# A change to a kernel

A Trainium2 kernel in raw Bass. Each change is traced through the code before it is run; then its result is given, and at the end why.

## The inputs

From the reference program:

~~~python
D_MODEL = 1024
BATCH = 1
SEQ = 512
DEPTH = 1
ATTN_WIDTH = D_MODEL // 2
ATTN_HEAD_DIM = 64
ATTN_QK_DIM = ATTN_HEAD_DIM // 2
ATTN_HEADS = ATTN_WIDTH // ATTN_HEAD_DIM
POOL_WIDTH = D_MODEL // 4
POOL_WINDOWS = (2, 4, 8, 16)
POOL_GROUPS = len(POOL_WINDOWS)
POOL_GROUP_DIM = POOL_WIDTH // POOL_GROUPS
CONV_WIDTH = D_MODEL // 4
CONV_GROUPS = 4
CONV_K = 3
MIX_WIDTH = ATTN_WIDTH + POOL_WIDTH + CONV_WIDTH
IN_WIDTH = 3 * ATTN_WIDTH + POOL_WIDTH + 3 * CONV_WIDTH
D_FF = ((8 * D_MODEL // 3 + 255) // 256) * 256
Q_BLOCK = 128
EPS = 1e-6
N_MEM = 256
BLOCK = 128
FOX_HEADS = 8
FOX_HD = 64
SWA_HEADS = 8
SWA_KV_HEADS = 2
SWA_HD = 64
WINDOW = 128
MEM_HEADS = 4
MEM_HD = 128
N_BRANCH = 3
PEER_HEADS = 8
N_KEYS = 128
N_EXPERTS = N_KEYS * N_KEYS
PEER_QD = 256
PEER_TOPK = 16
PEER_CHUNK = 128
NEG_INF = -1e30
FOX_W = FOX_HEADS * FOX_HD
SWA_W = SWA_HEADS * SWA_HD
SWA_KV_W = SWA_KV_HEADS * SWA_HD
MEM_W = MEM_HEADS * MEM_HD
_drawn_inputs = setup_inputs
def setup_inputs(seed=0):
    out = dict(first_inputs(seed))
    for name, value in second_inputs(seed + 1).items():
        if name != "x":
            out[name + "_2"] = value
    return out
def setup_inputs(seed=0):
    import zlib
    import numpy as np
    out = dict(_drawn_inputs(seed))
    spreads = {}
    factors = {'lambda_q1': 8.0,
     'lambda_k1': 8.0,
     'lambda_q2': 5.238,
     'lambda_k2': 8.0,
     'norm1_g_2': 5.862,
     'b_gate_2': 8.0,
     'fox_q_g_2': 8.0,
     'fox_k_g_2': 8.0,
     'swa_q_g_2': 8.0,
     'swa_k_g_2': 8.0,
     'swa_sinks_2': 37.2,
     'mem_norm_g_2': 8.0,
     'mem_q_g_2': 8.0,
     'mem_k_g_2': 8.0,
     'norm2_g_2': 40.035}
    for name, (base, spread) in spreads.items():
        noise = np.random.default_rng([zlib.crc32(name.encode()), seed]).standard_normal(out[name].shape)
        drawn = base * np.exp(spread * noise) if base else spread * noise
        out[name] = jnp.asarray(drawn.astype(out[name].dtype))
    for name, factor in factors.items():
        out[name] = (out[name] * factor).astype(out[name].dtype)
    return out
~~~

## The kernel

This version passes the check below. Parts that the changes do not touch are left out, as marked.

~~~python
from contextlib import ExitStack
import concourse.bass as bass
from concourse import mybir
P = 128
T = 512
QT = T // P
D = 1024
KD = D // P
DFF = 2816
FT = DFF // P
FFN_GROUPS = (8, 8, 6)
HEADS = 8
# ... lines 13 to 15 left out
KEYS = 128
TOPK = 16
# ... lines 18 to 20 left out
SLAB = 2048
PARTS = 4
PART = SLAB // PARTS
N_ADA = 6 * D // 256
ADA_FIRST = 8
ADA_LATER_AT = 10
N_MID = 93
# ... lines 28 to 37 stand in the diff
I32 = mybir.dt.int32
ALU = mybir.AluOpType
ACT = mybir.ActivationFunctionType
AX = mybir.AxisListType.X
# ... lines 42 to 50 left out
TABLES = [("ident", 128), ("mean_all", 128), ("mean_64", 128), ("mean_128", 128), ("distance", 896),
          ("pool_recip", 1024), ("causal", 128), ("upto", 512), ("swa_distance", 256), ("swa_mask", 256), ("iota", 128),
          ("iota16", 16)]
TABLE_AT = {}
N_TABLE = 0
# ... lines 56 to 62 stand in the diff
        self.count = {}
# ... lines 64 to 72 stand in the diff
        def sem(name):
            return ctx.enter_context(nc.semaphore(name))
        X = sb("X", [P, KD, T])
        A_hi = sb("A_hi", [P, KD, T], F32R)
        A_lo = sb("A_lo", [P, KD, T], F32R)
        with nc.sbuf_tensor("B_plain", [P, KD, T], F32) as B_plain:
            pass
        B_hi = sb("B_hi", [P, KD, T], F32R)
        with nc.sbuf_tensor("B_lo_plain", [P, KD, T], F32) as B_lo_plain:
            pass
        B_lo = sb("B_lo", [P, KD, T], F32R)
        raw = sb("raw", [P, 2, SLAB])
        with nc.sbuf_tensor("W_plain", [P, 4, SLAB], F32) as W_plain:
            pass
# ... lines 87 to 92 stand in the diff
        mod = sb("mod", [P, 48])
        gs = sb("gs", [P, 2, KD])
        small = sb("small", [P, 56])
# ... lines 96 to 102 stand in the diff
                size *= n
            v = arena[:, start:start + size]
            if len(shape) == 2:
                v = v.rearrange("p (a b) -> p a b", b=shape[1])
            if len(shape) == 3:
                v = v.rearrange("p (a b c) -> p a b c", b=shape[1], c=shape[2])
            return v
        ident, mean_all, mean_64, mean_128 = (tab[:, i * P:(i + 1) * P] for i in range(4))
# ... lines 111 to 124 left out
        upto = at(16384, 512)
# ... lines 126 to 139 left out
        rest_a = at(7168, 2, KEYS)
        cand = at(7424, 2, 256)
        cand_rest = at(7936, 256)
        iota16 = at(8192, TOPK)
# ... lines 144 to 161 stand in the diff
        ada_times_c = sem("ada_times_c")
        zero_ready = sem("zero_ready")
        slab_half = sem("slab_half")
        slab_split = sem("slab_split")
        slab_used = sem("slab_used")
        const_loaded, table_loaded = sem("const_loaded"), sem("table_loaded")
        lin_ready = [sem(f"lin_ready{i}") for i in range(4)]
        lin_free = [sem(f"lin_free{i}") for i in range(4)]
        work_ready = [sem(f"work_ready{i}") for i in range(2)]
# ... lines 171 to 191 left out
        hot_ready, hot_used = sem("hot_ready"), sem("hot_used")
        g_copied, g_stored = sem("g_copied"), [sem("g_stored0"), sem("g_stored1")]
        pair_loaded = [sem("pair_loaded0"), sem("pair_loaded1")]
        gelu_stored = [sem("gelu_stored0"), sem("gelu_stored1")]
# ... lines 196 to 201 stand in the diff
            "ffn": (X, T, lambda k: gs[:, 1, k:k + 1], lambda k: mod[:, 24 + k:25 + k], "A"),
            "final": (X, T, lambda k: c_("g_final", k), None, None),
            "second": (X, T, lambda k: c_("g_norm1", k), None, "A"),
            "mem": (mem_t, MEM, lambda k: c_("g_mem", k), None, "B"),
# ... lines 206 to 253 left out
        def _(sp):
            base = N_ADA + N_MID + PAIRS
            sp.dma_start(c_row, cols_in[:, N_COLS:N_COLS + D]).then_inc(c_loaded, 16)
            for s in range(2):
                sp.dma_start(raw[:, s, :], stream[s, :, :]).then_inc(slab_loaded[s], 16)
            sp.dma_start(X[:, :, :], x_in.rearrange("(k p) t -> p k t", p=P)).then_inc(const_loaded, 16)
            for s in range(4):
                sp.dma_start(W_plain[:, s, :], stream[2 + s, :, :]).then_inc(ada_loaded[s], 16)
            def load_slab(n, place):
                sp.dma_start(raw[:, place, :], stream[n, :, :]).then_inc(slab_loaded[place], 16)
            for s in range(6, ADA_FIRST + 2):
                sp.wait_ge(ada_used, s - 5 if s < ADA_FIRST else s - 1)
                load_slab(s, s % 2)
            for s in range(2, ADA_LATER_AT):
                sp.wait_ge(slab_split, s - 1)
                load_slab(ADA_FIRST + s, s % 2)
            for s in range(ADA_FIRST, N_ADA + 2):
                if s < ADA_FIRST + 2:
                    sp.wait_ge(slab_split, ADA_LATER_AT - 1 + s - ADA_FIRST)
                else:
                    sp.wait_ge(ada_used, s - 1)
                load_slab(ADA_LATER_AT + s, s % 2)
            tail = (base - N_ADA) % 2
            with sp.Fori(N_ADA + ADA_LATER_AT + 2, base - tail - 1, 2) as s:
                for j in range(2):
                    sp.wait_ge(slab_split, s + (j - 1 - N_ADA))
                    sp.dma_start(raw[:, j, :], stream[s + j, :, :]).then_inc(slab_loaded[j], 16)
            for s in range(base - tail, base):
                sp.wait_ge(slab_split, s - 1 - N_ADA)
                sp.dma_start(raw[:, s % 2, :], stream[s, :, :]).then_inc(slab_loaded[s % 2], 16)
            def value_slab(s, j):
                slot = (base + j) % 2
                sp.wait_ge(slab_split, s + (j + base - N_ADA - 1))
                sp.dma_start(raw[:, slot, :], stream[s + (base + j), :, :]).then_inc(slab_loaded[slot], 16)
            def pair(s, j):
                if isinstance(s, int):
                    sp.wait_ge(g_stored[j], 8 * GB)
                    sp.wait_ge(g_stored[1 - j], 8 * GB)
# ... lines 292 to 298 stand in the diff
            for j in range(2):
                value_slab(0, j)
            for j in range(2):
                pair(0, j)
            with sp.Fori(2, PAIRS - 1, 2) as s:
# ... lines 304 to 322 stand in the diff
                    pool.wait_ge(slab_used, s + (j - 1))
                def high(part):
                    cols = slice(PART * part, PART * part + PART)
                    pool.tensor_copy(W_hi[:, j, cols], raw[:, j, cols]).then_inc(slab_half, 1)
                def low(part):
                    cols = slice(PART * part, PART * part + PART)
                    pool.wait_ge(slab_half, s * PARTS + (PARTS * j + part + 1))
# ... lines 330 to 336 left out
                low(PARTS - 1).then_inc(slab_split, 1)
            pool.memset(zero[:, :], 0.0).then_inc(zero_ready, 1)
# ... lines 339 to 344 left out
            for s in range(ADA_FIRST, N_ADA):
                pool.wait_ge(slab_loaded[s % 2], 8 * (s - s % 2 + ADA_LATER_AT - 4) + 16)
                w = ada_rows(raw[:, s % 2, :])
                pool.tensor_tensor(w, w, c_rows, ALU.mult).then_inc(ada_times_c, 1)
# ... lines 349 to 359 stand in the diff
            at_ = {"slab": 0, "lin": 0, "work": 0, "turn": 0, "values": 0}
            ready_in = [0, 0, 0, 0]
            mm = pe.matmul
# ... lines 363 to 375 left out
            def slab_done(last):
                tile_signal.append((slab_used, at_["slab"]))
                last.then_inc(slab_used, 1)
# ... lines 379 to 390 left out
            def slab():
                s = at_["slab"]
                at_["slab"] += 1
                pe.wait_ge(slab_split, s + 1)
# ... lines 395 to 402 left out
            def w_tile(slot, a, n=P):
                return W_hi[:, slot, a:a + n], W_lo[:, slot, a:a + n]
            def act_tile(which, k, a=0, n=T):
                hi, lo = (A_hi, A_lo) if which == "A" else (B_hi, B_lo)
                return hi[:, k, a:a + n], lo[:, k, a:a + n]
            def features_on_partitions(which, n_slabs, kts=KD, n=T, beside=iter(())):
                for _ in range(n_slabs):
                    slot = slab()
# ... lines 411 to 416 left out
            def behind_split(which, ks=range(KD), waits=range(KD), n_slabs=1, stride=256):
                slots = [slab() for _ in range(n_slabs)]
                per_slab = stride // P
                banks = [lin() for _ in range(n_slabs * per_slab)]
                for k in ks:
                    if k in waits:
                        take(lo_ready)
                    for i, b in enumerate(banks):
                        lh, ll = w_tile(slots[i // per_slab], stride * k + P * (i % per_slab))
                        rh, rl = act_tile(which, k)
# ... lines 427 to 433 left out
                                tile_signal.append((slab_used, at_["slab"] - n_slabs + 1 + i // per_slab))
                                last.then_inc(slab_used, 1)
            def tokens_on_partitions(which, n_slabs, blocks, first=0, width=256, beside=iter(())):
                for _ in range(n_slabs):
                    if width == 256:
                        slot = slab()
                    else:
                        slot = (N_ADA + at_["slab"] - 1) % 2
# ... lines 442 to 467 left out
            def attention(kind):
# ... lines 469 to 486 left out
                            queries, keys_ = act_tile("B", h // 2, P * q, P), act_tile("A", h // 2)
# ... lines 488 to 504 left out
                def values(u):
# ... lines 506 to 521 left out
                    for i in range(2 * per_head * q, 2 * per_head * (q + 1)):
# ... lines 523 to 527 left out
                        to = bank[gate["bank"]][:, :]
                        (lh, ll), (rh, rl) = w_tile(gate["slot"], 256 * k + P * (m % 2)), act_tile("A", k)
# ... lines 530 to 585 left out
            for br in BRANCHES:
# ... lines 587 to 592 left out
                        lin_done(product(bank[b][:, 0:HEADS], [(act_tile("A", k, P * q, P),
                                                                (wf_hi[:, k, :], wf_lo[:, k, :]))
                                                               for k in range(KD)]), b)
                    stage()
                elif br == "swa":
                    slot = slab()
                    b = lin()
                    lin_done(product(bank[b][:, :], [(w_tile(slot, 256 * k), act_tile("A", k))
                                                     for k in range(KD)]), b)
# ... lines 602 to 616 left out
                slot = slab()
                for m in range(4):
                    b = lin()
                    last = product(bank[b][:, :], [(w_tile(slot, 512 * k + P * m), act_tile("B", k))
                                                   for k in range(4)])
# ... lines 622 to 633 left out
            def u_half(s, odd, j, before=N_MID, token=None):
                slot = (N_ADA + before + odd + (s if isinstance(s, int) else 0)) % 2
# ... lines 636 to 646 stand in the diff
                        token(k)
            def u_slabs(first, n):
                for s in range(first, first + n):
                    for j in range(2):
                        u_half(s, 0, j)
            for h in range(HEADS):
# ... lines 653 to 657 left out
                for q in range(QT):
# ... lines 659 to 664 left out
                    if q in (1, 2):
                        u_half(h, 0, q - 1, before=at_["slab"] - h)
# ... lines 667 to 711 stand in the diff
            outputs_of(PAIRS - 2, 1, final=True)
        @block.scalar
        def _(act):
# ... lines 715 to 717 left out
            def step(ins):
                own[0] += 1
                ins.then_inc(act_step, 1)
                act.wait_ge(act_step, own[0])
            def stage_end():
                act.drain().then_inc(act_stage, 1)
                take(dve_stage)
            def load(to, name):
                a, b = TABLE_AT[name]
                act.dma_start(to, tables_in[:, a:b]).then_inc(table_loaded, 16)
# ... lines 728 to 759 left out
            def norm(name):
                src, n, _, shift, to = NORMS[name]
# ... lines 762 to 792 left out
            def attention(kind):
# ... lines 794 to 800 left out
                for u in range(len(us) + 3):
                    if u < len(us):
                        h, q = us[u]
                        w = P * (a["k1"](q) - a["k0"](q))
                        for p in range(a["parts"]):
# ... lines 806 to 814 left out
                            act.activation(p_place(kind, u, p, turn0)[:, 0:w], L_SLOTS[kind][i % places][:, 0:w],
                                           ACT.Exp, scale=-1.0, bias=small[:, 24 + i % places:25 + i % places],
                                           accum_out=small[:, 28 + i % 4:29 + i % 4]).then_inc(exp_ready, 1)
# ... lines 818 to 987 left out
            act.drain().then_inc(act_stage, 1)
            take(dve_stage)
            act.dma_start(keys.rearrange("p i k -> p (i k)"), keys_in).then_inc(table_loaded, 16)
# ... lines 991 to 994 left out
            act.drain().then_inc(act_stage, 1)
            def gelus(s, odd=0, tokens=None):
                p = (s + odd) % 2 if isinstance(s, int) else odd % 2
                out_ = gelu_out[:, 2 * p:2 * p + 2, :]
                for j in range(2):
                    if tokens:
                        tokens(j)
                    if j == 0:
                        act.wait_ge(a_ready, s + (odd + 1))
                        if not isinstance(s, int) or s >= 2:
                            act.wait_ge(gelu_stored[p], s * 8 + (odd - p) * 8)
# ... lines 1006 to 1015 stand in the diff
                    n = w + QT * (h - 1) - 1
                    act.wait_ge(work_ready[n % 2], n // 2 + 1)
                for half in range(2):
                    copy_to(peer_q[:, h % 2, half, :])
                gelus(h)
            at_["work"] += QT * HEADS
            take(small_ready)
            act.activation(eq[:, 512:1024], eq[:, 0:512], ACT.Exp).then_inc(small_done, 1)
# ... lines 1024 to 1030 stand in the diff
                act.activation(picks_t[:, :, P * q:P * q + P],
                               bank[6 + n % 2][:, 0:3 * P].rearrange("p (i t) -> p i t", i=3), ACT.Copy)\
# ... lines 1033 to 1045 stand in the diff
                            j = per_half * half + 4 * i
                            act.wait_ge(hot_used, t + (GT * q + j + 8))
                            act.activation(stage[:, :, bass.ds(t + j, 4)],
                                           bank[4 + j // 4 % 2][:, :].rearrange("p (t e) -> p e t", t=4), ACT.Copy)\
                                .then_inc(g_copied, 4)
                    for odd in range(2):
                        gelus(s, first + odd, lambda j: tokens(2 * odd + j))
# ... lines 1053 to 1071 stand in the diff
            at_ = {"tile": 0, "work": 0, "turn": 0, "exp": 0, "normed": 0}
            own = [0]
            def step(ins):
                own[0] += 1
                ins.then_inc(dve_step, 1)
                dve.wait_ge(dve_step, own[0])
            def stage_end():
                dve.drain().then_inc(dve_stage, 1)
                take(act_stage)
# ... lines 1081 to 1097 left out
            def rest(k, source, to, first, n=T, followed=True):
                take(hi_ready)
                hi, lo = (A_hi, A_lo) if to == "A" else (B_hi, B_lo)
# ... lines 1101 to 1106 left out
            def norm(name, before=None):
                src, n, gain, shift, to = NORMS[name]
# ... lines 1109 to 1111 left out
                hi, lo = (A_hi, A_lo) if to == "A" else (B_hi, B_lo)
# ... lines 1113 to 1151 left out
            def attention(kind):
# ... lines 1153 to 1156 left out
                def logits(u):
# ... lines 1158 to 1167 left out
                    for p in range(a["parts"]):
# ... lines 1169 to 1175 left out
                        first, times = 3.0e38, -1.0
# ... lines 1177 to 1180 left out
                        elif kind == "swa":
                            bias, first = swa_bias[:, h % 2, 256 - w:256], small[:, 48 + h:49 + h]
# ... lines 1183 to 1187 left out
                def normalise(u):
# ... lines 1189 to 1207 left out
                    else:
                        dve.tensor_scalar(S[4 + u % 2][:, 0:w], p0[:, 0:w], inv, None, ALU.mult).then_inc(p_ready, 1)
# ... lines 1210 to 1220 left out
            for h in range(HEADS):
                rows = slice(64 * (h % 2), 64 * (h % 2) + 64)
                dve.memset(small[rows, 12 + h // 2:13 + h // 2], -(2.0 ** (h + 1)) * 32 ** -0.5)
            def ada_product(s):
                if 2 <= s < 6:
                    dve.wait_ge(ada_loaded[s - 2], 16)
                else:
                    dve.wait_ge(slab_loaded[s % 2], 16 if s < 2 else 32)
                w = ada_rows(ada_place(s))
                dve.tensor_tensor(w, w, c_rows, ALU.mult).then_inc(ada_times_c, 1)
# ... lines 1231 to 1242 left out
            dve.tensor_scalar(small[:, 48:56], c_("sinks", 0, 8), -1.0, None, ALU.mult)
            dve.tensor_scalar(small[:, 17:18], c_("g_swa_q"), HD ** -0.5, None, ALU.mult)
            dve.tensor_scalar(small[:, 18:19], c_("g_mem_q"), P ** -0.5, None, ALU.mult)
# ... lines 1246 to 1251 stand in the diff
                a = 8 + 24 * i
                return dve.scalar_tensor_tensor(out=gs[:, i, :], in0=mod[:, a:a + 8], scalar=1.0, in1=c_(g, 0, 8),
                                                op0=ALU.add, op1=ALU.mult)
# ... lines 1255 to 1277 left out
            step(dve.drain())
            for i in range(2):
# ... lines 1280 to 1286 left out
                dve.tensor_tensor(y, y, b_gate_t[:, i, :], ALU.mult).then_inc(whole_ready, 1)
# ... lines 1288 to 1290 left out
            for g in range(2):
# ... lines 1292 to 1298 left out
                for r, sums in ((0, a), (1, b)):
                    rows = slice(64 * r, 64 * r + 64)
# ... lines 1301 to 1417 left out
            for h in range(HEADS):
                skip(2)
                for q in range(QT):
                    b, n = work()
                    c = cand[:, q % 2, :]
                    first, second = (top_v[:, q, h, TOPK * i:TOPK * i + TOPK] for i in range(2))
# ... lines 1424 to 1428 left out
                    dve.tensor_tensor(c.rearrange("p (i j) -> p i j", i=TOPK),
                                      first.unsqueeze(2).to_broadcast([P, TOPK, TOPK]),
                                      second_psum.unsqueeze(1).to_broadcast([P, TOPK, TOPK]),
                                      ALU.add).then_inc(work_free[b], 1)
# ... lines 1433 to 1452 left out
            dve.tensor_copy(iota16_psum, iota16)
            dve.tensor_scalar(iwu[:, 0, :], si, 4, None, ALU.logical_shift_right)
            step(dve.tensor_scalar(iwu[:, 1, :], si, 15, None, ALU.bitwise_and))
# ... lines 1456 to 1477 stand in the diff
                                  gelu_in[:, j, :].rearrange("p (i q t) -> p i q t", i=2, q=GB),
# ... lines 1479 to 1496 stand in the diff
    a = w.reshape(k, P, w.shape[1]).transpose(1, 0, 2).reshape(P, -1)
    out = np.zeros((P, SLAB), np.float32)
    out[:, :a.shape[1]] = a
    return out
def _stream(i):
    import numpy as np
    slabs = []
    def columns(w, first=0, last=None):
        for a in range(first, w.shape[1] if last is None else last, 256):
            slabs.append(_slab(w[:, a:a + 256]))
    ada = i["w_ada"][0].T.reshape(N_ADA, 2, P, D).transpose(0, 2, 1, 3).reshape(N_ADA, P, SLAB)
# ... lines 1508 to 1550 left out
def _columns(i):
# ... lines 1552 to 1554 left out
    def rows(a):
# ... lines 1556 to 1570 left out
    return np.ascontiguousarray(np.concatenate([parts[n] for n, _ in COLS] + [rows(i["c"])], 1))
# ... lines 1572 to 1589 left out
    return np.ascontiguousarray(np.concatenate([out[n].astype(np.float32) for n, _ in TABLES], 1))
def kernel(**inputs):
# ... lines 1592 to 1594 left out
    i = {k: np.asarray(v) for k, v in inputs.items()}
    keys_t = np.stack([i["peer_keys1_2"][0], i["peer_keys2_2"][0]], 1).reshape(16, KEYS, P).transpose(2, 0, 1)\
# ... lines 1597 to 1606 stand in the diff
~~~

## The check

Each version is built for the chip and then run in the instruction-level simulator with its race detector on. The run must end, and the outputs must be finite and agree with the reference within bounds. A version can fail by a data race, a semaphore race, a deadlock, NaN or inf, wrong values, a read of memory that it has not written, or a refusal by the build. The simulator fills memory that was never written with NaN and refuses most reads of bytes that still belong to an earlier tile. The race detector takes semaphore waits and drains, with what follows from them, as order. Queue order serves between TensorE's matmuls and transposes, except in the row-tile case below; on another engine it does not order a compute instruction's write after an earlier compute instruction's read, whatever the distance. It also counts as data races, when nothing orders them, two engines on one PSUM bank and 32-partition quadrant, reads included; two matmuls from different row tiles of one tiling mode into one bank and quadrant; and two Pool instructions in which different Q7 cores both read or both write the same 16 partitions, the cores being counted from each operand's start partition. A wait on an engine's compute instruction covers its earlier compute instructions. Most reads of SBUF or PSUM bytes last written under another tensor's name are refused, padding included.

## Change 1, to the kernel above

~~~diff
--- before.py
+++ after.py
@@ -28,10 +28,17 @@
 IN_PARTS = N_MID + N_MID % 2
 PAIRS = KEYS // 2
 GT = 64
-GB = T // GT
-U_PICKS, U_TOKENS, U_BETWEEN = 8, 4, 2
-assert HEADS + U_PICKS + GB * (U_TOKENS + U_BETWEEN) == PAIRS and GT % (8 * U_TOKENS) == 0
+TD = T - P
+GB = TD // GT
+U_PICKS = 8
+U_BLOCKS = ((8, 0), (8, 0), (8, 0), (8, 0), (8, 0), (4, 4))
+assert HEADS + U_PICKS + sum(a + b for a, b in U_BLOCKS) == PAIRS and len(U_BLOCKS) == GB and GB % 2 == 0
 U_AT = HEADS + U_PICKS
+HOT_AT = N_MID + U_AT
+SLOTS = 128
+DOTS, DOT_TOKENS = 8, 20
+assert SLOTS // DOTS * DOT_TOKENS == TD - GT
+V_GATHERS = SLOTS // PAIRS
 F32 = mybir.dt.float32
 F32R = mybir.dt.float32r
 U32 = mybir.dt.uint32
@@ -56,7 +63,7 @@
 for _name, _width in TABLES:
     TABLE_AT[_name] = (N_TABLE, N_TABLE + _width)
     N_TABLE += _width
-ARENA = 19170
+ARENA = 18944
 class Taken:
     def __init__(self, eng):
         self.eng = eng
@@ -64,9 +71,9 @@
     def take(self, sem, k=1):
         self.count[sem.name] = self.count.get(sem.name, 0) + k
         self.eng.wait_ge(sem, self.count[sem.name])
-def build(nc, x_in, stream, cols_in, tables_in, mem_in, keys_in, out):
+def build(nc, x_in, stream, cols_in, tables_in, mem_in, keys_in, u_rows, v_rows, out):
     g_dram = nc.dram_tensor("gates_dram", [GB, P, KEYS, GT], F32, kind="Internal").ap()
-    gelu_dram = nc.dram_tensor("gelu_dram", [PAIRS, P, 2 * T], F32, kind="Internal").ap()
+    gelu_dram = nc.dram_tensor("gelu_dram", [PAIRS, P, 2, TD], F32, kind="Internal").ap()
     with ExitStack() as ctx:
         def sb(name, shape, dt=F32):
             return ctx.enter_context(nc.sbuf_tensor(name, shape, dt))
@@ -87,6 +94,7 @@
         W_hi = sb("W_hi", [P, 2, SLAB], F32R)
         W_lo = sb("W_lo", [P, 2, SLAB], F32R)
         tab = sb("tab", [P, 512])
+        ident_r = sb("ident_r", [P, P], F32R)
         col = sb("col", [P, N_COLS])
         wf_hi = sb("wf_hi", [P, KD, HEADS], F32R)
         wf_lo = sb("wf_lo", [P, KD, HEADS], F32R)
@@ -96,7 +104,8 @@
         zero = sb("zero", [P, 1])
         beat = sb("beat", [P, 1])
         arena = sb("arena", [P, ARENA])
-        bank = [ctx.enter_context(nc.psum_tensor(f"bank{i}", [P, 512], F32)) for i in range(8)]
+        two_banks = [ctx.enter_context(nc.psum_tensor(f"banks{2 * i}", [P, 1024], F32)) for i in range(4)]
+        bank = [two_banks[i // 2][:, 512 * (i % 2):512 * (i % 2) + 512] for i in range(8)]
         def at(start, *shape):
             size = 1
             for n in shape:
@@ -144,18 +153,23 @@
         sel = at(3072, 2, QT, P)
         iota_psum = bank[0][:, 0:KEYS]
         iota16_psum = bank[0][:, KEYS:KEYS + TOPK]
-        top_f = [bank[1 + q // 2][:, 256 * (q % 2):256 * (q % 2) + 256].rearrange("p (h s) -> p h s", h=HEADS)
+        top_f = [bank[2 + q // 2][:, 256 * (q % 2):256 * (q % 2) + 256].rearrange("p (h s) -> p h s", h=HEADS)
                  for q in range(QT)]
         eq = at(8720, 2048)
         picks = at(10768, QT, 3, P)
         iw = at(2048, 2, QT * P)
-        picks_t = at(16384, 3, T)
+        picks_t = at(16384, 3, TD)
+        index, dots, gates = at(17536, P), at(17664, P), at(17792, P)
+        h_rows, y_rows = two_banks[1], two_banks[3]
         iota = at(17920, KEYS)
-        hot = at(18048, 4, 2, KEYS)
+        hot = at(17920, 4, 2, KEYS)
         g_stage = at(0, 2, KEYS * GT)
         gate_t = [(B_plain if i < 4 else B_lo_plain)[:, 4 + i % 4, :] for i in range(KD)]
-        gelu_in, g_in, prod = at(0, 2, 2 * T), at(2048, 2, 2 * T), at(4096, 2, 2 * T)
+        gelu_in, g_in, prod = at(0, 2, 2 * TD), at(2048, 2, 2 * TD), at(4096, 2, 2 * TD)
         gelu_out = B_plain[:, 0:4, :]
+        u_got = [B_lo_plain[:, 2 * i:2 * i + 2, :].rearrange("p a b -> p (a b)") for i in range(4)]
+        v_got = [at(8192 + D * i, D) for i in range(4)]
+        y_tok = at(12288, QT, D)
         slab_loaded = [sem("slab_loaded0"), sem("slab_loaded1")]
         ada_loaded = [sem(f"ada_loaded{i}") for i in range(4)]
         ada_used = sem("ada_used")
@@ -196,6 +210,13 @@
         a_ready, gelu_ready, act_ready = sem("a_ready"), sem("gelu_ready"), sem("act_ready")
         act_hi_ready, act_lo_ready = sem("act_hi_ready"), sem("act_lo_ready")
         x_done, stored = sem("x_done"), sem("stored")
+        index_ready = sem("index_ready")
+        u_gathered, v_gathered = [sem(f"u_gathered{i}") for i in range(4)], [sem(f"v_gathered{i}") for i in range(4)]
+        u_dotted, v_added = sem("u_dotted"), sem("v_added")
+        rows_ready = sem("rows_ready")
+        dots_gelu = sem("dots_gelu")
+        x_rows_ready = sem("x_rows_ready")
+        block_done = sem("block_done")
         block = ctx.enter_context(nc.Block())
         NORMS = {
             "first": (X, T, lambda k: gs[:, 0, k:k + 1], lambda k: mod[:, k:k + 1], "A"),
@@ -292,7 +313,8 @@
                 else:
                     sp.wait_ge(act_ready, s + (j - 1))
                 sp.wait_ge(gelu_stored[j], s * 8 + 16)
-                sp.dma_start(gelu_in[:, j, :], gelu_dram[s + j, :, :]).then_inc(pair_loaded[j], 16)
+                sp.dma_start(gelu_in[:, j, :], gelu_dram[s + j, :, :, :].rearrange("p i t -> p (i t)"))\
+                    .then_inc(pair_loaded[j], 16)
                 sp.dma_start(g_in[:, j, :].rearrange("p (q x) -> p q x", q=GB),
                              g_dram[:, :, bass.ds(s * 2 + 2 * j, 2), :].rearrange("q p e t -> p q (e t)"))\
                     .then_inc(pair_loaded[j], 16)
@@ -304,19 +326,22 @@
                 for j in range(2):
                     value_slab(s, j)
                     pair(s, j)
-            sp.wait_ge(x_done, 1)
-            sp.dma_start(out.rearrange("(k p) t -> p k t", p=P), X[:, :, :]).then_inc(stored, 16)
-            sp.wait_ge(stored, 16)
+            for n, q in enumerate((QT - 1, *range(QT - 1))):
+                sp.wait_ge(x_done, 2 * n + 2)
+                sp.dma_start(out[P * q:P * q + P, :], y_tok[:, q, :]).then_inc(stored, 16)
+            sp.wait_ge(stored, 16 * QT)
         @block.gpsimd
         def _(pool):
-            def split_whole(s, j, ada=N_ADA - 4):
-                pool.wait_ge(slab_loaded[j], s * 8 + (8 * ada + 16))
-                pool.wait_ge(slab_used, s + (j - 1))
-                pool.tensor_tensor(beat[:, :], zero[:, :], zero[:, :], ALU.add)
+            def low_of(s):
+                pool.wait_ge(slab_half, s + (IN_PARTS * (PARTS - 1) + 1))
+                pool.tensor_tensor(W_lo[:, s % 2, :], raw[:, s % 2, :], W_hi[:, s % 2, :].bitcast(F32), ALU.subtract)\
+                    .then_inc(slab_split, 1)
+            def split_whole(s):
+                j = s % 2
+                pool.wait_ge(slab_loaded[j], (s - j) * 8 + (8 * (N_ADA - 4) + 16))
+                pool.wait_ge(slab_used, s - 1)
                 pool.tensor_copy(W_hi[:, j, :], raw[:, j, :]).then_inc(slab_half, 1)
-                pool.wait_ge(slab_half, s + (IN_PARTS * (PARTS - 1) + j + 1))
-                pool.tensor_tensor(W_lo[:, j, :], raw[:, j, :], W_hi[:, j, :].bitcast(F32), ALU.subtract)\
-                    .then_inc(slab_split, 1)
+                low_of(s)
             def split(s, j, ada=N_ADA - 4):
                 pool.wait_ge(slab_loaded[j], s * 8 + (8 * ada + 16))
                 if not isinstance(s, int) or s >= 2:
@@ -349,11 +374,30 @@
             with pool.Fori(ADA_LATER_AT, IN_PARTS - 1, 2) as s:
                 for j in range(2):
                     split(s, j)
-            with pool.Fori(IN_PARTS, n - n % 2 - 1, 2) as s:
-                for j in range(2):
-                    split_whole(s, j)
-            if n % 2:
-                split_whole(n - 1, 0)
+            def gather(k, got, rows, gathered, used):
+                if k >= 4:
+                    pool.wait_ge(used, k - 3)
+                pool.indirect_dma_start(got[k % 4], None, rows, bass.IndirectOffsetOnAxis(ap=index[:, k:k + 1].bitcast(U32), axis=0))\
+                    .then_inc(gathered[k % 4], 16)
+            n_u = 0
+            for s in range(IN_PARTS, N_MID + PAIRS + 2):
+                split_whole(s)
+                if s >= HOT_AT and n_u < SLOTS:
+                    if s == HOT_AT:
+                        pool.wait_ge(index_ready, 1)
+                    upto = min(SLOTS, (s - HOT_AT) * 8 * DOTS // DOT_TOKENS + 3)
+                    for k in range(n_u, upto):
+                        gather(k, u_got, u_rows, u_gathered, u_dotted)
+                    n_u = upto
+            assert n_u == SLOTS
+            for i in range(2):
+                pool.wait_ge(g_stored[i], 8 * GB)
+            for s in range(N_MID + PAIRS + 2, N_MID + 2 * PAIRS + 2):
+                if s < n:
+                    low_of(s)
+                k = V_GATHERS * (s - (N_MID + PAIRS + 2))
+                for i in range(V_GATHERS):
+                    gather(k + i, v_got, v_rows, v_gathered, v_added)
         @block.tensor
         def _(pe):
             take = Taken(pe).take
@@ -636,11 +680,12 @@
                 pe.wait_ge(slab_split, s + (odd + before + 1))
                 if not isinstance(s, int) or s + odd > 0:
                     pe.wait_ge(gelu_ready, s * 2 + (2 * odd + j - 1))
+                to = bank[6 + j][:, 0:TD]
                 for k in range(KD):
-                    (lh, ll), (rh, rl) = w_tile(slot, D * j + P * k), act_tile("A", k)
-                    mm(bank[6 + j][:, :], lh, rh, start=k == 0, stop=False)
-                    mm(bank[6 + j][:, :], lh, rl, start=False, stop=False)
-                    last = mm(bank[6 + j][:, :], ll, rh, start=False, stop=k == KD - 1)
+                    (lh, ll), (rh, rl) = w_tile(slot, D * j + P * k), act_tile("A", k, 0, TD)
+                    mm(to, lh, rh, start=k == 0, stop=False)
+                    mm(to, lh, rl, start=False, stop=False)
+                    last = mm(to, ll, rh, start=False, stop=k == KD - 1)
                     if k == KD - 1:
                         last.then_inc(slab_used if j else a_ready, 1)
                     if token:
@@ -667,45 +712,70 @@
                 at_["slab"] += 1
             u_slabs(HEADS, U_PICKS)
             stage()
-            for q in range(QT):
+            for k in range(KD):
+                hi, lo = act_tile("A", k, TD, P)
+                to = h_rows[:, P * k:P * k + P]
+                mm(to, hi, ident_r[:, :], start=True, stop=False, skip_group_check=True)
+                last = mm(to, lo, ident_r[:, :], start=False, stop=True, skip_group_check=True)
+            last.then_inc(rows_ready, 1)
+            for q in range(QT - 1):
                 b = turn()
                 for i in range(3):
                     last = pe.transpose(bank[6 + b][:, P * i:P * i + P], picks[:, q, i, :], ident)
                 last.then_inc(turn_ready[b], 1)
             stage()
             pe.drain().then_inc(hot_used, 4)
-            for q in range(GB):
-                per_half = GT // (2 * U_TOKENS)
-                first = U_AT + (U_TOKENS + U_BETWEEN) * q
-                with pe.Fori(0, U_TOKENS - 1, 2) as s:
+            first = U_AT
+            for q, (with_tokens, between) in enumerate(U_BLOCKS):
+                per_half = GT // (2 * with_tokens)
+                every = KD // per_half
+                with pe.Fori(0, with_tokens - 1, 2) as s:
                     t = s * (2 * per_half)
                     for half in range(4):
                         def token(k):
-                            j = per_half * half + k
+                            if k % every:
+                                return
+                            j = per_half * half + k // every
                             if j % 4 == 0:
                                 pe.wait_ge(g_copied, t + (GT * q + j + 4))
                             pe.wait_ge(hot_ready, t + (GT * q + j + 1))
                             mm(bank[4 + j // 4 % 2][:, P * (j % 4):P * (j % 4) + P], hot[:, j % 4, 0, :],
                                hot[:, j % 4, 1, :], start=True, stop=True).then_inc(hot_used, 1)
                         u_half(s, first + half // 2, half % 2, token=token)
-                u_slabs(first + U_TOKENS, U_BETWEEN)
-            def outputs_of(s, odd, first=False, final=False):
+                u_slabs(first + with_tokens, between)
+                first += with_tokens + between
+            pe.wait_ge(g_copied, TD + 8)
+            pe.wait_ge(gelu_ready, KEYS)
+            pe.wait_ge(u_dotted, SLOTS)
+            for q in (QT - 1, *range(QT - 1)):
+                for m in range(KD):
+                    last = mm(two_banks[q][:, P * m:P * m + P], X[:, m, P * q:P * q + P], ident, start=True, stop=False,
+                              skip_group_check=True)
+                last.then_inc(x_rows_ready, 1)
+            def outputs_of(s, odd, final=False):
                 slot = (N_ADA + N_MID + PAIRS + odd) % 2
                 pe.wait_ge(slab_split, s + (odd + N_MID + PAIRS + 1))
                 pe.wait_ge(act_lo_ready, s + (odd + 1))
-                for j in range(2):
-                    for m in range(KD):
-                        lh, ll = w_tile(slot, D * j + P * m)
-                        rh, rl = act_tile("B", 4 + 2 * odd + j)
-                        mm(bank[m][:, :], lh, rh, start=first and j == 0, stop=False, skip_group_check=True)
-                        mm(bank[m][:, :], lh, rl, start=False, stop=False, skip_group_check=True)
-                        last = mm(bank[m][:, :], ll, rh, start=False, stop=final and j == 1, skip_group_check=True)
-                last.then_inc(slab_used, 1)
-            pe.wait_ge(g_copied, T + 8)
-            pe.wait_ge(gelu_ready, KEYS)
-            outputs_of(0, 0, first=True)
-            outputs_of(0, 1)
-            with pe.Fori(2, PAIRS - 3, 2) as s:
+                def part(q, half, j):
+                    to = two_banks[q][:, 512 * half:512 * half + 512]
+                    lh, ll = act_tile("B", 4 + 2 * odd + j, P * q, P)
+                    rh, rl = w_tile(slot, D * j + 512 * half, 512)
+                    mm(to, lh, rh, start=False, stop=False, skip_group_check=True)
+                    mm(to, ll, rh, start=False, stop=False, skip_group_check=True)
+                    return mm(to, lh, rl, start=False, stop=final and j == 1, skip_group_check=True)
+                if final:
+                    for q in range(QT - 1):
+                        for half in range(2):
+                            for j in range(2):
+                                last = part(q, half, j)
+                        last.then_inc(block_done, 1)
+                else:
+                    for j in range(2):
+                        for q in range(QT - 1):
+                            for half in range(2):
+                                last = part(q, half, j)
+                    last.then_inc(slab_used, 1)
+            with pe.Fori(0, PAIRS - 3, 2) as s:
                 for odd in range(2):
                     outputs_of(s, odd)
             outputs_of(PAIRS - 2, 0)
@@ -1006,10 +1076,9 @@
                     else:
                         n = 2 * s + 2 + N_MID - HEADS if isinstance(s, int) and s < HEADS else s + (odd + 1 + N_MID)
                         act.wait_ge(slab_used, n)
-                    act.activation(out_[:, j, :], bank[6 + j][:, :], ACT.Gelu).then_inc(gelu_ready, 1)
+                    act.activation(out_[:, j, 0:TD], bank[6 + j][:, 0:TD], ACT.Gelu).then_inc(gelu_ready, 1)
                 act.wait_ge(gelu_ready, s * 2 + (2 * odd + 2))
-                act.dma_start(gelu_dram[s + odd, :, :], out_.rearrange("p j t -> p (j t)"))\
-                    .then_inc(gelu_stored[p], 16)
+                act.dma_start(gelu_dram[s + odd, :, :, :], out_[:, :, 0:TD]).then_inc(gelu_stored[p], 16)
             w = at_["work"]
             for h in range(HEADS):
                 if h >= 2:
@@ -1024,7 +1093,7 @@
             for s in range(HEADS, HEADS + U_PICKS):
                 gelus(s)
             stage_end()
-            for q in range(QT):
+            for q in range(QT - 1):
                 n = at_["turn"]
                 at_["turn"] += 1
                 act.wait_ge(turn_ready[n % 2], n // 2 + 1)
@@ -1033,13 +1102,13 @@
                     .then_inc(turn_free[n % 2], 1)
             stage_end()
             act.drain().then_inc(g_copied, 8)
-            for q in range(GB):
+            first = U_AT
+            for q, (with_tokens, between) in enumerate(U_BLOCKS):
                 if q >= 2:
                     act.wait_ge(g_stored[q % 2], 16 * (q // 2))
                 stage = g_stage[:, q % 2, :].rearrange("p (e t) -> p e t", t=GT)
-                per_half = GT // (2 * U_TOKENS)
-                first = U_AT + (U_TOKENS + U_BETWEEN) * q
-                with act.Fori(0, U_TOKENS - 1, 2) as s:
+                per_half = GT // (2 * with_tokens)
+                with act.Fori(0, with_tokens - 1, 2) as s:
                     t = s * (2 * per_half)
                     def tokens(half):
                         for i in range(per_half // 4):
@@ -1053,19 +1122,35 @@
                 act.wait_ge(g_copied, 8 + GT * (q + 1))
                 act.dma_start(g_dram[q].rearrange("p e t -> p (e t)"), g_stage[:, q % 2, :])\
                     .then_inc(g_stored[q % 2], 16)
-                for s in range(first + U_TOKENS, first + U_TOKENS + U_BETWEEN):
+                for s in range(first + with_tokens, first + with_tokens + between):
                     gelus(s)
+                first += with_tokens + between
+            act.wait_ge(u_dotted, SLOTS)
+            act.activation(dots, dots, ACT.Gelu).then_inc(dots_gelu, 1)
+            def high(s, j):
+                slab = s + (j + N_MID + PAIRS)
+                slot = (N_MID + PAIRS + j) % 2
+                act.wait_ge(slab_loaded[slot], s * 8 + (8 * (N_MID + PAIRS + j - slot + N_ADA - 4) + 16))
+                act.wait_ge(slab_used, slab - 1)
+                act.activation(W_hi[:, slot, :], raw[:, slot, :], ACT.Copy).then_inc(slab_half, 1)
             def operand(s, j):
                 act.wait_ge(act_ready, s + (j + 1))
                 if not isinstance(s, int):
                     act.wait_ge(slab_used, s + (j + N_MID + PAIRS - 1))
-                act.activation(B_hi[:, 4 + 2 * j:6 + 2 * j, :], prod[:, j, :].rearrange("p (i t) -> p i t", i=2),
+                act.activation(B_hi[:, 4 + 2 * j:6 + 2 * j, 0:TD], prod[:, j, :].rearrange("p (i t) -> p i t", i=2),
                                ACT.Copy).then_inc(act_hi_ready, 1)
             for j in range(2):
                 operand(0, j)
             with act.Fori(2, PAIRS - 1, 2) as s:
                 for j in range(2):
+                    high(s, j)
                     operand(s, j)
+            act.wait_ge(v_added, SLOTS)
+            act.activation(y_tok[:, QT - 1, 0:512], bank[6][:, :], ACT.Copy).then_inc(x_done, 1)
+            for q in range(QT - 1):
+                act.wait_ge(block_done, q + 1)
+                act.wait_ge(x_done, 2 * q + 2)
+                act.activation(y_tok[:, q, 0:512], bank[2 * q][:, :], ACT.Copy).then_inc(x_done, 1)
         @block.vector
         def _(dve):
             take = Taken(dve).take
@@ -1246,6 +1331,7 @@
             take(small_done, 2)
             step(dve.tensor_tensor(small[:, 7:8], small[:, 5:6], small[:, 4:5], ALU.subtract))
             dve.tensor_scalar(small[:, 6:7], small[:, 7:8], -LAMBDA_INIT, None, ALU.add)
+            dve.tensor_copy(ident_r[:, :], ident)
             dve.tensor_tensor(wf_lo[:, :, :], c_("w_forget", 0, 64).rearrange("p (k h) -> p k h", k=KD),
                               wf_hi[:, :, :].bitcast(F32), ALU.subtract)
             def gain(i, g):
@@ -1456,22 +1542,41 @@
             for q in range(QT):
                 dve.tensor_copy(top_f[q], top_iu[:, q, :, :])
             step(dve.tensor_copy(sel.rearrange("p i q s -> p (i q s)"), iwu.rearrange("p i s -> p (i s)")))
-            for q in range(QT):
+            for q in (QT - 1, *range(QT - 1)):
                 for i in range(2):
                     step(dve.tensor_tensor(eq3, sel[:, i, q, :].unsqueeze(2).to_broadcast([P, P, TOPK]),
                                            iota16_psum.unsqueeze(1).to_broadcast([P, P, TOPK]), ALU.is_equal))
                     step(dve.tensor_tensor(eq4, eq4, top_f[q][:, :, TOPK * i:TOPK * i + TOPK].unsqueeze(2)
                                            .to_broadcast([P, HEADS, TOPK, TOPK]), ALU.mult))
                     step(dve.tensor_reduce(picks[:, q, i, :], eq3, AX, ALU.add))
-            stage_end()
-            stage_end()
-            with dve.Fori(0, T - 3, 4) as t:
+                if q == QT - 1:
+                    step(dve.scalar_tensor_tensor(out=dots, in0=picks[:, q, 0, :], scalar=float(KEYS), in1=picks[:, q, 1, :],
+                                                  op0=ALU.mult, op1=ALU.add))
+                    dve.tensor_copy(index.bitcast(U32), dots).then_inc(index_ready, 1)
+                    dve.tensor_copy(gates, picks[:, q, 2, :])
+            stage_end()
+            stage_end()
+            def one_hot(t, j):
+                dve.wait_ge(hot_used, t + (j + 1))
+                dve.tensor_scalar(hot[:, j % 4, 0, :], iota_psum, picks_t[:, 0, bass.ds(t + j, 1)], None, ALU.is_equal)
+                dve.tensor_scalar(hot[:, j % 4, 1, :], iota_psum, picks_t[:, 1, bass.ds(t + j, 1)],
+                                  picks_t[:, 2, bass.ds(t + j, 1)], ALU.is_equal, ALU.mult)\
+                    .then_inc(hot_ready, 1)
+            def dot(k, c):
+                dve.wait_ge(u_gathered[c % 4], k * 4 + (16 * (c // 4) + 16))
+                dve.scalar_tensor_tensor(out=u_got[c % 4], in0=u_got[c % 4], scalar=1.0, in1=h_rows[:, :], op0=ALU.mult,
+                                         op1=ALU.mult, accum_out=dots[:, bass.ds(k + c, 1)]).then_inc(u_dotted, 1)
+            dve.wait_ge(rows_ready, 1)
+            with dve.Fori(0, SLOTS // DOTS, 1) as n:
+                c = 0
+                for j in range(DOT_TOKENS):
+                    one_hot(n * DOT_TOKENS, j)
+                    if (j + 1) * DOTS // DOT_TOKENS > c:
+                        dot(n * DOTS, c)
+                        c += 1
+            with dve.Fori(TD - GT, TD - 3, 4) as t:
                 for j in range(4):
-                    dve.wait_ge(hot_used, t + (j + 1))
-                    dve.tensor_scalar(hot[:, j, 0, :], iota_psum, picks_t[:, 0, bass.ds(t + j, 1)], None, ALU.is_equal)
-                    dve.tensor_scalar(hot[:, j, 1, :], iota_psum, picks_t[:, 1, bass.ds(t + j, 1)],
-                                      picks_t[:, 2, bass.ds(t + j, 1)], ALU.is_equal, ALU.mult)\
-                        .then_inc(hot_ready, 1)
+                    one_hot(t, j)
             def gated(s, j):
                 dve.wait_ge(pair_loaded[j], s * 16 + 32)
                 dve.tensor_tensor(prod[:, j, :].rearrange("p (i q t) -> p i q t", i=2, q=GB),
@@ -1479,18 +1584,35 @@
                                   g_in[:, j, :].rearrange("p (q i t) -> p i q t", i=2, q=GB), ALU.mult)\
                     .then_inc(act_ready, 1)
                 dve.wait_ge(act_hi_ready, s + (j + 1))
-                dve.tensor_tensor(B_lo[:, 4 + 2 * j:6 + 2 * j, :], prod[:, j, :].rearrange("p (i t) -> p i t", i=2),
-                                  B_hi[:, 4 + 2 * j:6 + 2 * j, :].bitcast(F32), ALU.subtract)\
+                dve.tensor_tensor(B_lo[:, 4 + 2 * j:6 + 2 * j, 0:TD], prod[:, j, :].rearrange("p (i t) -> p i t", i=2),
+                                  B_hi[:, 4 + 2 * j:6 + 2 * j, 0:TD].bitcast(F32), ALU.subtract)\
                     .then_inc(act_lo_ready, 1)
+            def add_rows(s, j):
+                for i in range(V_GATHERS):
+                    k = s * V_GATHERS + (V_GATHERS * j + i)
+                    c = V_GATHERS * j + i
+                    dve.wait_ge(v_gathered[c], s * (8 * V_GATHERS // 2) + 16)
+                    dve.wait_ge(v_added, k)
+                    dve.scalar_tensor_tensor(out=y_rows[:, :], in0=v_got[c], scalar=dots[:, bass.ds(k, 1)], in1=y_rows[:, :],
+                                             op0=ALU.mult, op1=ALU.add).then_inc(v_added, 1)
+            dve.wait_ge(dots_gelu, 1)
+            step(dve.tensor_tensor(dots, dots, gates, ALU.mult))
             for j in range(2):
                 gated(0, j)
+            dve.wait_ge(x_rows_ready, 1)
+            for j in range(2):
+                add_rows(0, j)
             with dve.Fori(2, PAIRS - 1, 2) as s:
                 for j in range(2):
                     gated(s, j)
-            dve.wait_ge(slab_used, N_MID + 2 * PAIRS)
-            for m in range(KD):
-                dve.tensor_tensor(X[:, m, :], bank[m][:, :], X[:, m, :], ALU.add)
-            dve.drain().then_inc(x_done, 1)
+                    add_rows(s, j)
+            dve.wait_ge(v_added, SLOTS)
+            dve.wait_ge(x_done, 1)
+            dve.tensor_copy(y_tok[:, QT - 1, 512:1024], bank[7][:, :]).then_inc(x_done, 1)
+            for q in range(QT - 1):
+                dve.wait_ge(block_done, q + 1)
+                dve.wait_ge(x_done, 2 * q + 3)
+                dve.tensor_copy(y_tok[:, q, 512:1024], bank[2 * q + 1][:, :]).then_inc(x_done, 1)
 def _slab(w):
     import numpy as np
     k = w.shape[0] // P
@@ -1597,10 +1719,11 @@
         .reshape(P, 16 * KEYS)
     arrays = {"x_t": np.ascontiguousarray(i["x"][0].T), "weights": _stream(i), "columns": _columns(i),
               "tables": _tables(), "mem_t_in": np.ascontiguousarray(i["mem_2"][0].T),
-              "keys_t": np.ascontiguousarray(keys_t)}
+              "keys_t": np.ascontiguousarray(keys_t), "u_rows": np.ascontiguousarray(i["peer_u_2"][0]),
+              "v_rows": np.ascontiguousarray(i["peer_v_2"][0])}
     nc = bacc.Bacc("TRN2", target_bir_lowering=False, num_devices=1)
     args = [nc.dram_tensor(n, a.shape, F32, kind="ExternalInput").ap() for n, a in arrays.items()]
-    out = nc.dram_tensor("out_t", (D, T), F32, kind="ExternalOutput").ap()
+    out = nc.dram_tensor("out", (T, D), F32, kind="ExternalOutput").ap()
     build(nc, *args, out)
     r = run_bass_kernel_spmd(nc, [arrays], core_ids=[0])
-    return np.ascontiguousarray(r.results[0]["out_t"].T)[None]
+    return np.asarray(r.results[0]["out"])[None]
~~~

### Trace

1. The diff, hunk by hunk.
 - Constants: TD = 384, GB = 6, SLOTS = 128, DOTS = 8, DOT_TOKENS = 20, V_GATHERS = 128 // 64 = 2. ARENA falls to 18944.
 - `build`: gains `u_rows` and `v_rows`; `gelu_dram` is reshaped; `ident_r` is added; banks become pairs in `two_banks`.
 - Arena: `top_f` moves to banks 2 and 3. `picks_t`, `index`, `dots`, `gates` and `hot` are placed at 16384 to 18944. `u_got` is in `B_lo_plain`, `v_got` at 8192, `y_tok` at 12288.
 - Semaphores: `index_ready`, `u_gathered`, `v_gathered`, `u_dotted`, `v_added`, `rows_ready`, `dots_gelu`, `x_rows_ready`, `block_done`.
 - SP: loads reshaped pairs; stores `y_tok` per block on `x_done`.
 - Pool: `split_whole` loses the `beat` add; gathers of u and v rows; `low_of` alone for late slabs.
 - PE: `h_rows`, a token loop over `U_BLOCKS`, residual matmuls from X, outputs with tokens on partitions.
 - ACT: TD widths, `high`, final copies. DVE: dots, `add_rows`, final copies. Host: inputs and output layout.

2. Arena sums. `picks_t` is 3·384 = 1152, so 16384 to 17536. `index`, `dots` and `gates` follow at 17536, 17664 and 17792, to 17920. `hot` is 4·2·128 = 1024, to 18944 = ARENA. `iota` lies under `hot`, but `one_hot` reads `iota_psum`. `y_tok` is 12288 to 16384 and `v_got` 8192 to 12288. Both lie in `g_stage` (0 to 16384). Pool waits `pool.wait_ge(g_stored[i], 8 * GB)` = 48, and three stores of 16 per half give 48. The early arena tenants near 17536 are partly in left-out lines.

3. Can the u gathers stall the token loop? At s = HOT_AT + d, Pool has split that slab, then gathers up to floor(3.2d) + 3 rows. PE in slab d needs tokens up to 8d + 7, and the dots before that token number floor(0.4·(8d + 7)). For d = 1 that is 6 against 6 gathered, for d = 2 it is 9 against 9, for d = 4 it is 15 against 15, for d = 5 it is 18 against 19. The reuse wait `pool.wait_ge(used, k - 3)` at d = 5 (last k = 18) needs 15 dots, hence one-hot 37, which PE's slab 4 covers, since its split was issued before the gathers. At d = 40 the bound 131 is cut to 128. The u side runs through.

4. `dot` has one SBUF tensor (`u_got`) and one PSUM tensor (`h_rows`), within the Trainium skill's limit of one PSUM tensor input per VectorE instruction. In `h_rows` each 128-column piece is started and then completed by its `lo` matmul before the next start, so the clearing of bits harms nothing there. `dots` is overwritten by the dots only after the `stage_end` drains following the `index` copy. This closes.

5. Late slab counters. IN_PARTS = 94. The first 94 slabs give 4 to `slab_half`, later ones 1, so after slab s the count is 376 + (s − 94) + 1 = s + 283. `low_of` waits s + 94·3 + 1 = s + 283, which agrees. `split_whole` covers slabs 94 to 158. N_MID + PAIRS = 157, so slabs 157 and 158 are value slabs 0 and 1; from 159 on the high half comes from ACT's `high`.

6. The Pool tail by hand. At s = 159: `low_of(159)` waits `slab_half` 442, then gathers k = 0 and 1. At s = 160: `low_of(160)` waits 443, then gathers k = 2 and 3. Gather 2 is therefore behind `low_of(160)` in Pool's stream.

7. The ACT tail by hand. `operand(0, 0)`, `operand(0, 1)`, then in the Fori at s = 2: `high(2, 0)`, `operand(2, 0)`, `high(2, 1)`, `operand(2, 1)`. `high(2, 0)` is slab 159 and raises `slab_half` to 442. `high(2, 1)` is slab 160 and raises it to 443. Between them stands `act.wait_ge(act_ready, s + (j + 1))` = 3.

8. The DVE tail by hand. `gated(0, 0)` and `gated(0, 1)` bring `act_ready` to 2. Then `dve.wait_ge(x_rows_ready, 1)`, `add_rows(0, 0)`, `add_rows(0, 1)`, and only then the Fori with `gated(2, 0)`, the third increment.
 Does `add_rows(0, 0)` pass? It waits `v_gathered[0]` and `[1]` at 16. Gathers 0 and 1 need `high(2, 0)`, which needs `slab_used` 158, that is `outputs_of` for value slab 0. That needs `act_lo_ready` 1, given by `gated(0, 0)`. It passes.
 Does `add_rows(0, 1)` pass? With s = 0, j = 1, i = 0, c = 2 it waits `dve.wait_ge(v_gathered[c], s * (8 * V_GATHERS // 2) + 16)`, so `v_gathered[2]` ≥ 16. Only gather 2 raises it to 16.

9. The chain: DVE's `add_rows(0, 1)` waits for gather 2. Pool issues gather 2 after `low_of(160)`, which waits for `high(2, 1)`. ACT reaches `high(2, 1)` after `operand(2, 0)`, which waits `act_ready` 3. That increment comes from `gated(2, 0)`, behind `add_rows(0, 1)` in DVE's stream.
 Could another line raise one of these? `act_ready` is raised in the printed code only by `gated`, and `operand(0, 0)` waiting for 1 shows the count begins at zero. `slab_half` 443 is exact by step 5, and Pool makes no high copy past slab 158. Each `v_gathered[i]` starts at zero with one 16 per gather. Nothing breaks the cycle: it is a deadlock on every schedule.

10. The residual in PSUM. The loop `for m in range(KD)` issues `mm(two_banks[q][:, P * m:P * m + P], ..., start=True, stop=False` four times per bank. The Trainium skill's PSUM page says such a start clears the written-bits of the whole 2 KiB bank over the written quadrants. After m = 3 only columns 384 to 511 keep their bits. `part` then writes 512 columns with `start=False`, so columns 0 to 383 are overwritten and X is lost there for q = 0 to 2. Block 3 is added by VectorE and keeps X. This would give wrong values, but only once the final outputs exist.

11. Final copies. `x_done` goes 1 (ACT), 2 (DVE), then 2q + 3 and 2q + 4, and SP waits 2n + 2. `block_done` separates PE from the readers of bank pairs 0 to 2, and `x_rows_ready` with `v_added` from those of pair 3, while ACT reads even banks and DVE odd ones. These close.

12. Two faults stand. The lost residual of step 10 is only visible at the output. The cycle of step 9 closes at the first value-pair iteration and does not depend on timing, so it is met first. The forecast is that DVE, Pool, ACT and, behind them, PE and SP stop there.

Verdict before the run: it deadlocks (chance of passing: 3 in 100).

### Result

The version failed with a semaphore race.

~~~text
SemaphoreRace: Activation (I-13999) increments semaphore 109:slab_half from 441 to 442 and is not ordered after Pool (I-1312)'s wait for it >= 441, which can be met by Pool (I-1310) (incremented it to 441) and also by this update: on hardware the wait may pass after either.
~~~

## Trying a fix

The message sets ACT's increment of `slab_half` from 441 to 442 against Pool's wait for 441. Slab 158 brings the count to 158 + 283 = 441 and `low_of(158)` waits for it. The added `high(2, 0)`, slab 159, waits only for its load and `slab_used` 158, which cover slab 157. A repair can order each high copy after the preceding `slab_half` increment: a wait for slab + 282 does so, and also separates 442 from 443 without waiting for the low half. Two further faults stand behind it, those of steps 9 and 10. The gathers move before `low_of`, so gathers 2 and 3 need only `low_of(159)`, and the residual matmuls start once per bank.

~~~diff
--- before.py
+++ after.py
@@ -394,9 +394,9 @@
                 pool.wait_ge(g_stored[i], 8 * GB)
             for s in range(N_MID + PAIRS + 2, N_MID + 2 * PAIRS + 2):
-                if s < n:
-                    low_of(s)
                 k = V_GATHERS * (s - (N_MID + PAIRS + 2))
                 for i in range(V_GATHERS):
                     gather(k + i, v_got, v_rows, v_gathered, v_added)
+                if s < n:
+                    low_of(s)
         @block.tensor
         def _(pe):
@@ -750,5 +750,5 @@
             for q in (QT - 1, *range(QT - 1)):
                 for m in range(KD):
-                    last = mm(two_banks[q][:, P * m:P * m + P], X[:, m, P * q:P * q + P], ident, start=True, stop=False,
+                    last = mm(two_banks[q][:, P * m:P * m + P], X[:, m, P * q:P * q + P], ident, start=m % 4 == 0, stop=False,
                               skip_group_check=True)
                 last.then_inc(x_rows_ready, 1)
@@ -1133,4 +1133,5 @@
                 act.wait_ge(slab_loaded[slot], s * 8 + (8 * (N_MID + PAIRS + j - slot + N_ADA - 4) + 16))
                 act.wait_ge(slab_used, slab - 1)
+                act.wait_ge(slab_half, slab + IN_PARTS * (PARTS - 1))
                 act.activation(W_hi[:, slot, :], raw[:, slot, :], ACT.Copy).then_inc(slab_half, 1)
             def operand(s, j):
~~~

ACT now increments only after the count that Pool awaits. `low_of(159 + m)` now also waits for `v_added` 2m - 2, which needs only gathers already issued and earlier pairs, so no cycle remains. With one start per bank, the later pieces find clear bits and overwrite, and `part` adds to X everywhere. The risk is a further fault in the tail, which no run has reached: the row additions, final copies or stores. The printed counts there agree. Chance of passing: 77 in 100.

The patched version passed the check.

The run confirms that the three hunks together leave no reported race or deadlock and give values within bounds; none was tested alone, and the patched version was not run on a chip. It cures the fault. The value gathers and the change's other parts stay. Given up is low halves issued ahead of gathers: they now queue behind the gathers' `v_added` waits. An ACT wait for `slab_split` ≥ slab would also order the increment.

## Why change 1 failed

For a wait for at least a count, an increment that it did not count is safe when it is ordered after the wait, or after the increments that the wait counted; ordered after neither, it races if the wait can be met by it in place of one that the wait counted. The simulator's message applies this rule. Before the change Pool alone, in the printed lines, made the high copies, raised the semaphore and waited for it.

The second fault is a cycle of waits across in-order streams: an item that one engine needs must not be issued behind a wait that this engine satisfies only later. The third is the Trainium skill's PSUM rule that a start clears the written-bits of a whole bank over the written quadrants, so a later accumulation overwrites earlier pieces.

Chip harm from the race is unclear. The GPSIMD page warns of reads from partitions that a different core wrote, whereas Pool's copy and subtract of slab 158 use the same partitions, so each core reads its own.

The trace in hindsight. Step 5 is right in its sums but stopped short: "`low_of` waits s + 94·3 + 1 = s + 283, which agrees." Only the totals were matched, though the same step says that ACT's `high` takes over at slab 159. The order between the two engines' increments was never asked.

The cycle of steps 8 and 9 stands on recount, but no run shows it alone. Step 12 wrongly put it first: the cycle needs ACT to have issued `high(2, 0)`, and the run was refused at that increment. In the patched version gathers 2 and 3 precede `low_of(160)`, so the cycle is gone.

Step 10's cleared written-bits also stand by the PSUM page; no run tested them alone. The patched version has `start=m % 4 == 0`.

To carry over. When part of a counted series of increments moves to a second engine on the same semaphore, matching totals is not enough: check each wait against each increment that it does not count, the first one on the new engine above all. That increment, if the wait can be met by it in place of one that the wait counts, must be ordered after the wait, or after the increments which the wait counts.
